# A change to a kernel

A Trainium2 kernel in raw Bass. Each change is traced through the code before it is run; then its result is given, and at the end why.

## The inputs

From the reference program:

~~~python
D_MODEL = 1024
BATCH = 1
SEQ = 1024
DEPTH = 1
M_WIDTH = D_MODEL // 2
M_HEADS = 4
M_HEAD_DIM = M_WIDTH // M_HEADS
M_CHUNK = 64
M_CONV = 4
N_WIDTH = D_MODEL - M_WIDTH
N_HEADS = 8
N_KV_GROUPS = 2
N_HEAD_DIM = N_WIDTH // N_HEADS
KV_WIDTH = N_KV_GROUPS * N_HEAD_DIM
CMP_BLOCK = 32
CMP_STRIDE = 16
CMP_HIDDEN = 2 * N_HEAD_DIM
SLC_BLOCK = 64
SLC_TOPK = 16
WINDOW = 512
NSA_Q_BLOCK = 32
ROPE_THETA = 10000.0
MOE_GROUPS = 4
EXPERTS_PER_GROUP = 8
N_EXPERTS = MOE_GROUPS * EXPERTS_PER_GROUP
TOP_K_IN_GROUP = 2
EXPERT_FF = D_MODEL // 2
MOE_ROW_BLOCK = 128
RMS_EPS = 1e-6
IN_WIDTHS = (M_WIDTH, M_WIDTH, M_WIDTH, M_WIDTH, M_HEADS, M_HEADS, N_WIDTH, KV_WIDTH, KV_WIDTH, KV_WIDTH, KV_WIDTH, KV_WIDTH, KV_WIDTH, 3 * N_HEADS)
IN_WIDTH = sum(IN_WIDTHS)
kernel_name = 'hybrid_mlstm_nsa_hmoe_block'
~~~

The reference program's inputs, by name, type and shape:

~~~text
x: float32 [1, 1024, 1024]
c: float32 [1, 1024]
positions: int32 [1, 1024]
ada_w: float32 [1, 1024, 6144]
ada_b: float32 [1, 6144]
norm_mix_pre: float32 [1, 1024]
norm_mix_post: float32 [1, 1024]
norm_ffn_pre: float32 [1, 1024]
norm_ffn_post: float32 [1, 1024]
w_in: float32 [1, 1024, 3360]
mlstm_conv_w: float32 [1, 4, 1024]
mlstm_gate_b: float32 [1, 8]
mlstm_head_norm: float32 [1, 512]
cmp_pe_k: float32 [1, 32, 64]
cmp_w1_k: float32 [1, 2048, 128]
cmp_w2_k: float32 [1, 128, 64]
cmp_pe_v: float32 [1, 32, 64]
cmp_w1_v: float32 [1, 2048, 128]
cmp_w2_v: float32 [1, 128, 64]
w_out: float32 [1, 1024, 1024]
router_grp_w: float32 [1, 1024, 4]
router_grp_b: float32 [1, 4]
router_exp_w: float32 [1, 1024, 32]
router_exp_b: float32 [1, 32]
expert_w1: float32 [1, 32, 1024, 512]
expert_w3: float32 [1, 32, 1024, 512]
expert_w2: float32 [1, 32, 512, 1024]
~~~

## The kernel

This version passes the check below. Parts that the changes do not touch are left out, as marked.

~~~python
from contextlib import ExitStack
import numpy as np
import concourse.bass as bass
from concourse import mybir
F32 = mybir.dt.float32
I32 = mybir.dt.int32
BF16 = mybir.dt.bfloat16
ALU = mybir.AluOpType
ACT = mybir.ActivationFunctionType
AX = mybir.AxisListType
P = 128
S = D = 1024
NT = S // P
KT = D // P
CH = S // 512
HD = 64
# ... lines 17 to 22 left out
NE = 32
# ... lines 24 to 28 left out
COS, SIN = 8192, 9216
CONV = 10240
MKT = 12294
# ... lines 32 to 34 left out
QT = RING0 + 8192
KSL, KWN, KCT = QT + 4096, QT + 5120, QT + 6144
VV = QT + 8224
MQT = VV + 2048
YM = MQT + 4096
SMALL = YM + 4096
WORDS = 53200
MH_SCALE = float(np.float32(P ** -0.5))
TWO_PI = 2 * np.pi
PI2_MID = float(np.round((TWO_PI - 6.28125) * 2 ** 21) / 2 ** 21)
PI2 = (6.28125, PI2_MID, TWO_PI - 6.28125 - PI2_MID)
# ... lines 46 to 53 stand in the diff
TWICE = ORDER.index(3)
assert ORDER[TWICE + 1] == NE
CAP_STEPS = (7, 14, 27)
# ... lines 57 to 61 left out
STEP_ROWS = [rows_of(place) for place in ORDER]
# ... lines 63 to 65 left out
    first, last = [], []
# ... lines 67 to 85 left out
OVER_FILLS = [[16 * fills[j] for j in slots] for slots in OVER_SLOT]
# ... lines 87 to 92 stand in the diff
    jobs += [("tok", t) for t in range(NT)] + [("kwn", c) for c in range(CH)] + ["gT"]
    for j in range(4):
        jobs += [("q", j, c) for c in range(CH)] + [("ada", 4)] * (j == 2)
    jobs += ["gcol", ("ada", 5)] + [(n, c) for n in ("kc", "ksl", "vc") for c in range(CH)] + [("ada", 6)]
    for j in range(4):
        jobs += [("mq", j, c) for c in range(CH)] + [("ada", 6 + j)] * (j > 0)
    for j in range(4):
        jobs += [("mk", j, c) for c in range(CH)] + [("ada", 10 + j)] * (j < 2)
    jobs += [("chid", 0), ("chid", 1), "kcmp", "vcmp"]
    jobs += [("mv", t) for t in range(NT)]
    jobs += [("S", 0), ("kr", 0)]
    for c in range(NT):
# ... lines 105 to 117 stand in the diff
    w_out = d["w_out"].rearrange("(k p) n -> p k n", p=P)
# ... lines 119 to 133 left out
IT_KWN, IT_NQ, IT_KC, IT_MQ, IT_MK, IT_MV, IT_MO = 4, 6, 7, 10, 12, 16, 19
# ... lines 135 to 141 stand in the diff
            return ctx.enter_context(nc.semaphore(name))
        arena = ctx.enter_context(nc.sbuf_tensor("arena", [P, WORDS], F32))
        ps = ctx.enter_context(nc.psum_tensor("ps", [P, 8, 512], F32))
        def view(at, *shape, parts=P):
            n = int(np.prod(shape))
            v = arena[0:parts, at:at + n]
            if len(shape) == 2:
                v = v.rearrange("p (a b) -> p a b", b=shape[1])
            if len(shape) == 3:
                v = v.rearrange("p (a b c) -> p a b c", b=shape[1], c=shape[2])
            return v
        small = [SMALL]
        def tiny(*shape, parts=P, dt=F32):
            at = small[0]
            small[0] += int(np.prod(shape))
            assert small[0] <= WORDS
            v = view(at, *shape, parts=parts)
            return v if dt is F32 else v.bitcast(dt)
# ... lines 160 to 164 left out
        ring = [view(RING0, KT, 512), view(RING0 + 4096, KT, 512), view(RING2, KT, 512)]
# ... lines 166 to 170 left out
        xn = view(XN, NT, D)
# ... lines 172 to 192 left out
        ident_b = tiny(P // 2).bitcast(BF16)
# ... lines 194 to 197 left out
        mod = tiny(48)
        scale1, shift1, scale2, shift2 = (tiny(KT) for _ in range(4))
# ... lines 200 to 216 left out
        eps_col = tiny(1)
# ... lines 218 to 232 left out
        d_old = nc.dram_tensor("d_old", (32, 1), F32).ap()
# ... lines 234 to 240 stand in the diff
        silu_c, ada_summed = sem("silu_c"), sem("ada_summed")
# ... lines 242 to 262 left out
        probs_T = [[view(MKT + 5120 + 512 * (2 * i + g), 512) for g in range(2)] for i in range(2)]
        out_T = [view(MKT + 7168 + 512 * k, 512) for k in range(2)]
        scaled = [view(KCT + 512 + 512 * k, 8, HD) for k in range(2)]
        mask_s, mask_w = view(10240, S), view(10240 + S, 640)
        ones_sq = view(MKT + 9472, P)
# ... lines 268 to 277 stand in the diff
        iota_b, iota128 = view(MKT + 10604, NB), view(MKT + 10476, P)
        iota32, iota8, iota4 = view(MKT + 10388, NE), view(MKT + 10420, 8), view(MKT + 10428, 4)
        iota8m, iota4m = view(MKT + 10432, 8), view(MKT + 10440, 4)
        iota_o = view(MKT + 10340, NOV)
        tile_no = view(MKT + 10460, 2 * NT)
        key_bias, pos_id = view(MKT + 10664, NE), view(MKT + 10700, 1)
        lane_hot = view(RING0, NT * P).bitcast(BF16).rearrange("p (n l) -> p n l", l=P)
# ... lines 285 to 292 stand in the diff
        row_f64, row_f32 = tiny(CAP_STEPS[2] - CAP_STEPS[0]), tiny(NE - CAP_STEPS[2] + CAP_STEPS[1] - CAP_STEPS[0])
# ... lines 294 to 309 left out
        rank, slot, far = (route(NT, NE) for _ in range(3))
# ... lines 311 to 315 left out
        key, place, shrink, cap, excess, over, over_inc, base, jump, ones32, own = (route(NE) for _ in range(11))
# ... lines 317 to 345 left out
        d_x2 = nc.dram_tensor("d_x2", (S, D), F32).ap()
        scale_f, shift_f = view(QT + 8192, KT), view(QT + 8200, KT)
        d_mod = nc.dram_tensor("d_mod", (4, D), F32).ap()
        d_xn = nc.dram_tensor("d_xn", (2 * S, D), F32).ap()
        d_y = nc.dram_tensor("d_y", (2 * S, D), F32).ap()
        scores_ready, row_max, probs_ready = sem("scores_ready"), sem("row_max"), sem("probs_ready")
        turn_done, turned_read = [[sem(f"{n}{g}") for g in range(2)] for n in ("turn_done", "turned_read")]
        pv_done, out_copied, heads_done = sem("pv_done"), sem("out_copied"), sem("heads_done")
# ... lines 354 to 361 stand in the diff
        x2_stored, x2_in = [sem(f"x2_stored{i}") for i in range(2)], [sem(f"x2_in{t}") for t in range(NT)]
# ... lines 363 to 370 left out
        mod_hop = sem("mod_hop")
# ... lines 372 to 378 stand in the diff
            return [0] if kind == "c" else list(range(max(0, t - 4) if kind == "w" else 0, t + 1))
# ... lines 380 to 444 left out
        def evacuate_turned(eng, copy, e, g):
            q = TURN[e[1:]]
            eng.wait_ge(turn_done[g], TURNED_AT[(e[1:], g)])
            if q >= 2:
                eng.wait_ge(pv_done, q - 1)
            copy(probs_T[q % 2][g], ps[:, 4 + g, :]).then_inc(turned_read[g], 1)
        def turned_at(k, rows):
# ... lines 452 to 470 stand in the diff
            ring_slot.append(slot_)
            ring_total[slot_] += 16 * len(pieces)
            ring_want.append(ring_total[slot_])
        def end_stage(eng, k):
            eng.drain().then_inc(stage_end[k], 1)
            eng.wait_ge(stage_end[k], 4)
        def chain(eng, step):
            count = [0]
            def link(ins):
                count[0] += 1
                ins.then_inc(step, 1)
                eng.wait_ge(step, count[0])
# ... lines 483 to 488 left out
        def _(sp):
            rows = [(0, "ada_b"), (48, "norm_mix_pre"), (56, "norm_mix_post"), (64, "norm_ffn_pre"),
                    (72, "norm_ffn_post"), (80, "c"), (88, "mlstm_head_norm")]
            for at_row, name in rows:
                src = d[name].rearrange("(r p) -> r p", p=P)
                sp.dma_start(vec[at_row:at_row + src.shape[0], :], src).then_inc(vec_in, 16)
            sp.dma_start(vec[92:124, :], d["mlstm_conv_w"].rearrange("j (r p) -> (j r) p", p=P)).then_inc(vec_in, 16)
            def load_ring(i):
                was, j = ring_before[i], ring_slot[i]
                if was in ada_of and ada_of[was] < 4:
                    sp.wait_ge(psum_ready, JOB[("adam", ada_of[was])] + 1)
                elif was in ada_of:
                    sp.wait_ge(ada_summed, ada_of[was] - 3)
                elif was is not None:
                    sp.wait_ge(psum_ready, JOB[last_job[was]] + 1)
                for col, part, src in ITEMS[i][1]:
                    if i == IT_CMP:
                        dst = view(RING2 + col, 16, P)
                    else:
                        dst = ring[j][:, :, col:col + src.shape[2]]
# ... lines 509 to 515 stand in the diff
                for a, n in enumerate("kv"):
                    src = d["cmp_pe_" + n].rearrange("(j o) d -> o d j", o=2)
                    for o in range(2):
                        sp.dma_start(pairs_kv[a][o * HD:(o + 1) * HD, S:S + 16], src[o]).then_inc(const_in, 16)
            sp.dma_start(w2c[:, 0, :], d["cmp_w2_k"]).then_inc(const_in, 16)
            sp.dma_start(w2c[:, 1, :], d["cmp_w2_v"]).then_inc(const_in, 16)
            sp.dma_start(gate_b, d["mlstm_gate_b"].broadcast_to([P, 8])).then_inc(const_in, 16)
            sp.dma_start(freq, d["rope_cols"]).then_inc(const_in, 16)
            sp.dma_start(pos_i, d["positions"].broadcast_to([P, S])).then_inc(const_in, 16)
            for i in range(5, IT_WOUT):
                load_ring(i)
            sp.wait_ge(psum_ready, JOB[("chid", 1)] + 1)
# ... lines 528 to 530 left out
            sp.dma_start(a_old, d_old.rearrange("r a -> a r").broadcast_to([P, 32])).then_inc(decay_in, 16)
# ... lines 532 to 548 left out
            def load_weight(j, n, e):
                src = d[f"expert_w{n}"][bass.ds(e, 1)]
                if n == 2:
                    sp.dma_start(w_down[j], src.rearrange("a (k p) n -> p (a k) n", p=P)).then_inc(w_in[j], 16)
                else:
                    sp.dma_start(w_up[j], src.rearrange("a (p k) n -> p (a k) n", p=P)).then_inc(w_in[j], 16)
            def load_static(v):
                n, q = LOADS[v]
                load_weight(SLOT_OF[LOADS[v]], n, PINNED[ORDER[q]])
# ... lines 558 to 566 left out
            for i, row in enumerate((gm_row, gf_row)):
# ... lines 568 to 596 stand in the diff
                n, q = LOADS[v]
                place = ORDER[q]
                e = sp.value_load(expert_at[place:place + 1, 0:1], min_val=0, max_val=NE - 1)
# ... lines 600 to 619 left out
            def load_residual(t):
                sp.dma_start(x2_back[t], d_x2[t * P:(t + 1) * P, :]).then_inc(x2_in[t], 16)
# ... lines 622 to 626 left out
            sp.wait_ge(y_stored[(NQ + 1) % 2], 16 * (sp_blocks // 2) + STORES[NQ + 1] - 8 * NE)
# ... lines 628 to 634 stand in the diff
                sp.wait_ge(g_done, t + 1)
# ... lines 636 to 638 left out
        def _(pool):
# ... lines 640 to 670 left out
            pool.wait_ge(psum_ready, JOB[("mv", NT - 1)] + 1)
# ... lines 672 to 678 left out
            nc.gpsimd.affine_select(out=mask_w[:, 0:P], in_=mask_w[:, 0:P], compare_op=ALU.is_gt, fill=NEG, base=0,
                                    pattern=[[1, P]], channel_multiplier=-1).then_inc(masks_in, 1)
            end_stage(pool, "C")
            link(nc.gpsimd.memset(ones_sq, 1.0))
            link(nc.gpsimd.memset(ones_b, 1.0))
            link(nc.gpsimd.memset(lower, 0.0))
            link(nc.gpsimd.affine_select(out=lower, in_=lower, compare_op=ALU.is_gt, fill=-1.0, base=0,
                                         pattern=[[1, P]], channel_multiplier=-1))
            for v_, n_, b_ in ((iota32, NE, 0), (iota8, 8, 0), (iota4, 4, 0), (iota8m, 8, -64), (iota4m, 4, -64),
# ... lines 688 to 694 left out
            for n in range(2):
                pool.wait_ge(ring_in[n], ring_want[IT_WOUT + n])
# ... lines 697 to 703 stand in the diff
            def gather_rows(q):
                rows, place = STEP_ROWS[q], ORDER[q]
# ... lines 706 to 710 left out
            def scatter_rows(q):
                rows, place, y = STEP_ROWS[q], ORDER[q], yo[q % 2]
                pool.wait_ge(yo_ready, q + 1)
                for width in parts_of(rows):
                    if width == P:
                        to, at_, y = d_y, row_tok[:, place:place + 1], yo[q % 2]
                    elif width == 64:
                        to, y = d_y.rearrange("r (a n) -> (r a) n", a=2), yo[q % 2][:, 0:512]
                        at_ = row_64[:, place - CAP_STEPS[0]:place - CAP_STEPS[0] + 1]
                    else:
                        to, y = d_y.rearrange("r (a n) -> (r a) n", a=4), yo[q % 2][:, 512:768]
                        j = place - CAP_STEPS[0] if rows == 96 else place - CAP_STEPS[2] + CAP_STEPS[1] - CAP_STEPS[0]
                        at_ = row_32[:, j:j + 1]
# ... lines 724 to 755 left out
        def _(act):
            link = chain(act, act_step)
            was_read(act, "vec")
            nc.scalar.activation(sc_rep, cols[:, 80:88].unsqueeze(2).broadcast_to([P, KT, 32]), ACT.Silu).then_inc(silu_c, 1)
# ... lines 760 to 766 stand in the diff
                                         accum_out=sum_sq[:, t:t + 1]).then_inc(sq_done, 1)
                act.wait_ge(norm_ms, c + 1)
                nc.scalar.activation(rstd[:, 4 * c:4 * c + 4], rstd[:, 4 * c:4 * c + 4], ACT.Sqrt).then_inc(norm_sqrt, 1)
# ... lines 770 to 776 left out
            for k in ON_ACT:
                for c in range(CH):
                    was_read(act, ("hT", c, k))
                nc.scalar.activation(hT[:, k, :], hT[:, k, :], ACT.Identity, scale=scale1[:, k:k + 1],
                                     bias=mod[:, k:k + 1]).then_inc(hT_act, 1)
# ... lines 782 to 884 left out
            for c in range(NT):
# ... lines 886 to 905 left out
                nc.scalar.activation(rs4[:, c % 2, :], ssq4[:, c % 2, :], ACT.Sqrt, scale=1.0 / P,
                                     bias=eps_col).then_inc(h_sqrt, 1)
            act.drain().then_inc(stage_end["C"], 1)
            for e in EVENTS:
                if e[0] == "scores":
# ... lines 911 to 917 left out
                    else:
                        n = key_count(t, kind)
                        for g in range(2):
                            act.wait_ge(row_max, u + g + 1)
                            p_ = probs[kind][g][h][:, 0:n]
                            nc.scalar.activation(p_, p_, ACT.Exp, scale=-1.0, bias=nmax[:, (u + g) % 8:(u + g) % 8 + 1],
                                                 accum_out=sums[:, t % 2, "csw".index(kind), 2 * h + g:2 * h + g + 1])\
# ... lines 925 to 927 left out
                if e[0] == "out_copy":
# ... lines 929 to 932 left out
                    nc.scalar.copy(out_T["sw".index(kind)], ps[:, 6, :]).then_inc(out_copied, 1)
# ... lines 934 to 970 stand in the diff
# ... lines 971 to 998 left out
            for j, t in enumerate(BY_PRODUCT):
                for k in range(2):
# ... lines 1001 to 1007 stand in the diff
                    act.wait_ge(g_summed, t // 2 + 1)
                    j = BY_PRODUCT.index(t)
                    return ps[:, 2 * j:2 * j + 2, :].rearrange("p a b -> p (a b)")
# ... lines 1011 to 1013 left out
            for t in range(NT):
# ... lines 1015 to 1018 left out
                nc.scalar.activation(junk_g, sum_of(t), ACT.Square, accum_out=sum_g[:, t % 2:t % 2 + 1]).then_inc(g_sq, 1)
                act.wait_ge(g_sq, t + 1)
                nc.scalar.activation(rs_g[:, t % 2:t % 2 + 1], sum_g[:, t % 2:t % 2 + 1], ACT.Sqrt, scale=1.0 / D,
                                     bias=eps_col).then_inc(g_sqrt, 1)
        @block.tensor
        def _(pe):
            def last_of(ins):
                ins.then_inc(psum_ready, 1)
# ... lines 1027 to 1269 left out
            def e_turn(t):
                for n, y in enumerate((ym, yn)):
                    b = claim(pe, ("yT", t, n))
                    for k in range(4):
                        last = nc.tensor.transpose(b[:, P * k:P * k + P], y[:, t, P * k:P * k + P], ident)
                    last_of(last)
# ... lines 1276 to 1282 stand in the diff
            def e_logits(t):
                b = claim(pe, ("lg", t))
                for k in range(KT):
                    if k % 4 == 0:
                        was_read(pe, ("xT2", t, k // 4))
                    last = nc.tensor.matmul(b[:, 0:36], h2T[:, k, :], w_router[:, k, :], start=(k == 0), stop=(k == KT - 1))
                last_of(last)
            def e_shift():
                pe.wait_ge(const_in, 208)
                pe.wait_ge(router_scaled, 2)
                b = claim(pe, "shift")
# ... lines 1294 to 1323 stand in the diff
            nc.tensor.matmul(b[:, 0:256], lower, hv, start=True, stop=True)
            last_of(nc.tensor.matmul(b[:, 256:512], ones_b, hv, start=True, stop=True))
# ... lines 1326 to 1426 left out
                    over_block(i, s)
# ... lines 1428 to 1434 stand in the diff
                                                start=(k == 0), stop=(k == 1))
                last.then_inc(g_summed, 1)
        @block.vector
        def _(dve):
# ... lines 1439 to 1654 left out
            for n_event, e in enumerate(EVENTS):
# ... lines 1656 to 1690 left out
                if e[0] == "out_turn":
# ... lines 1692 to 1700 left out
                    for k in (1, 0):
                        V.tensor_tensor(scaled[k], ps[:, 4 + k, :].rearrange("p (a n) -> p a n", n=HD),
                                        rsum[:, 1 + k, :].unsqueeze(2).broadcast_to([P, 8, HD]), ALU.mult).then_inc(outs_read[k], 1)
# ... lines 1704 to 1716 left out
            for edge in (64.0, 96.0):
# ... lines 1718 to 1773 stand in the diff
                return v.unsqueeze(2).broadcast_to([P, NT, n])
            def first_hot(onehot, index, values, best, eq, scratch, n, io, iom):
# ... lines 1776 to 1787 left out
            V.tensor_tensor(e2, m2, m1, ALU.subtract).then_inc(exp_args, 1)
# ... lines 1789 to 1859 left out
            read(V.tensor_tensor(row_tok, b[:, NB:2 * NB], tile_part, ALU.add), "table")
# ... lines 1861 to 1970 left out
~~~

## The check

Each version is built for the chip and then run in the instruction-level simulator with its race detector on. The run must end, and the outputs must be finite and agree with the reference within bounds. A version can fail by a data race, a semaphore race, a deadlock, NaN or inf, wrong values, a read of memory that it has not written, or a refusal by the build. The simulator fills memory that was never written with NaN and refuses most reads of bytes that still belong to an earlier tile.

## Change 1, to the kernel above

~~~diff
--- before.py
+++ after.py
@@ -46,8 +46,14 @@
 PI_IN = 3.1415925
 ROUND = 1.5 * 2 ** 23
 XN = MQT
-SLOT = [0, 4096, 8192, QT, QT + 4096, MQT, YM, MKT, MKT + 4096, MKT + 8192]
+SLOT = [0, QT, QT + 4096, MQT, YM, 4096, 8192, MKT, MKT + 4096, MKT + 8192]
 NS = 10
+PAIRS = NT // 2
+BY_NORM = [t for i in range(PAIRS) for t in (2 * i + 1, 2 * i)]
+NTH = {t: n for n, t in enumerate(BY_NORM)}
+PRODUCTS = (1, 6, 7, 5, 2, 4, 3)
+def product_at(i, m):
+    return 7 * i + PRODUCTS.index(m) + 1
 PINNED = (0, 16, 31)
 ORDER = [0, 27, 1, 28, 2, 29, 14, 7, 30, 15, 8, 16, 3, 32, 17, 9, 18, 19, 4, 10, 20, 21, 5, 11, 22, 23, 12, 6, 24, 25, 13, 26, 31]
 NQ = len(ORDER)
@@ -87,6 +93,10 @@
 STORES = [0, 0]
 for rows in STEP_ROWS:
     STORES.append(STORES[-2] + 16 * len(parts_of(rows)))
+TURN_BANKS = (1, 2, 3)
+P_BANK = {6: 6, 4: 6, 7: 7, 5: 0, 3: 0}
+def product_bank(i, m):
+    return P_BANK[m] if m in P_BANK else 4 + i % 2
 def job_list():
     jobs = ["vec"] + [("hT", 0, k) for k in range(KT)] + [("adam", 0)] + [("hT", 1, k) for k in range(4)]
     jobs += [("adam", 1)] + [("hT", 1, k) for k in range(4, KT)] + [("adam", 2), ("adam", 3), "ada03"]
@@ -105,13 +115,20 @@
         jobs += [("mo", c)]
         jobs += [("S", c + 1)] * (c + 1 < NT) + [("kr", c + 1)] * (c + 2 < NT) + [("num", c, p) for p in range(2)]
         jobs += [("kv", c, p) for p in range(2) if c + 1 < NT] + [("int", c, p) for p in range(2)]
-    jobs += [("yT", 0, 0), ("yT", 0, 1)]
-    for t in range(NT):
-        before = [("xT2", t - 1, 0), ("xT2", t - 1, 1)] if t else []
-        jobs += [("yT", t + 1, n) for n in range(2) if t + 1 < NT]
-        jobs += [("out", t, 0)] + before + [("out", t, 1)] + [("lg", t - 1) if t else "shift"]
-    jobs += [("xT2", NT - 1, 0), ("xT2", NT - 1, 1), ("lg", NT - 1), "rank", "table"]
-    return {n: i for i, n in enumerate(jobs)}
+    n_before = len(jobs)
+    jobs += [("yT", t, n) for t in range(2) for n in range(2)] + ["shift"]
+    for i in range(PAIRS + 1):
+        for t in (2 * i - 1, 2 * i - 2) if i else ():
+            jobs += [("xT2", t, 0), ("xT2", t, 1), ("lg", t)]
+        if i + 1 < PAIRS:
+            jobs += [("yT", t, n) for t in (2 * i + 2, 2 * i + 3) for n in range(2)]
+    jobs += ["rank", "table"]
+    place, used = {}, [0] * 8
+    for i, n in enumerate(jobs):
+        b = i % 8 if i < n_before else TURN_BANKS[(i - n_before) % len(TURN_BANKS)]
+        place[n] = (b, used[b])
+        used[b] += 1
+    return {n: i for i, n in enumerate(jobs)}, place
 def ring_items(d):
     w_in = d["w_in"].rearrange("(k p) n -> p k n", p=P)
     ada = d["ada_w"].rearrange("(k p) n -> p k n", p=P)
@@ -135,7 +152,7 @@
 IT_ADA = {0: 0, 1: 1, 2: 2, 3: 3, 4: 5, 5: 8, 6: 9, 7: 11, 8: 13, 9: 14, 10: 15, 11: 17}
 IT_CMP, IT_WOUT = 18, 20
 def build(nc, d, out):
-    JOB = job_list()
+    JOB, PLACE = job_list()
     ITEMS = ring_items(d)
     with ExitStack() as ctx:
         def sem(name):
@@ -234,7 +251,7 @@
         psum_ready = sem("psum_ready")
         bank_read = [sem(f"bank_read{i}") for i in range(8)]
         ring_in = [sem(f"ring_in{i}") for i in range(3)]
-        vec_in, x_in, const_in = sem("vec_in"), [sem(f"x_in{t}") for t in range(NT)], sem("const_in")
+        vec_in, tile_in, const_in = sem("vec_in"), [sem(f"tile_in{t}") for t in range(NT)], sem("const_in")
         pool_const, masks_in = sem("pool_const"), sem("masks_in")
         sq_done, norm_ms, norm_sqrt, xn_done = sem("sq_done"), sem("norm_ms"), sem("norm_sqrt"), sem("xn_done")
         mod_ready = sem("mod_ready")
@@ -268,10 +285,15 @@
         lower, ones_b = (view(MKT + 9600 + 64 * i, P // 2).bitcast(BF16) for i in range(2))
         E0 = MKT
         xt = [view(E0 + D * i, D) for i in range(2)]
-        yT = [view(E0 + D * (2 + i), KT, P) for i in range(2)]
-        y_row, junk_e = view(E0 + 4 * D, D), view(E0 + 5 * D, D)
-        xn2 = [view(E0 + D * (6 + i), D) for i in range(2)]
-        h2T = view(E0 + 8 * D, KT, P)
+        yT = [view(E0 + D * (2 + i), KT, P) for i in range(4)]
+        y_row = [view(E0 + D * (6 + i), D) for i in range(2)]
+        xn2 = [view(6656, D), view(E0 + 8704, D)]
+        h2T = view(5632, KT, P)
+        junk_e = view(7680, 512)
+        s1, s2, s4 = (view(4096 + 512 * i, 4, P) for i in range(3))
+        t1 = [view(COS + 512 * k, 512) for k in range(4)]
+        t2 = [view(at_, 512) for at_ in (E0 + 8192, MKT + 10702, MKT + 11214, MKT + 11726)]
+        t4 = [view(10240 + 512 * k, 512) for k in range(4)]
         logits = view(MKT + 9728, NT, 36)
         w_router = view(MKT + 10016, KT, 36)
         b_router = view(MKT + 10304, 36)
@@ -285,8 +307,8 @@
         tok_hot = view(RING0 + 2 * NT * P, 2 * NT * NB).bitcast(BF16).rearrange("p (n a b) -> p n a b", a=2, b=NB)
         pair_cmp = view(RING0, NE, NE)
         gm_row, gf_row = view(VV, D), view(VV + D, D)
-        ys, y_base, rs_y, xs_, rs_x = tiny(2), tiny(1), tiny(1), tiny(1), tiny(2)
-        w_shift = view(E0 + 7 * D, KT, 36)
+        ys, y_base, rs_y, xs_, rs_x = tiny(2, 2), tiny(2), tiny(2), tiny(2), tiny(2)
+        w_shift = view(6656, KT, 36)
         gates2 = tiny(2, NT)
         row_tok = tiny(NB, dt=I32)
         row_f = tiny(NB)
@@ -354,8 +376,10 @@
         out_turned, outs_read = sem("out_turned"), [sem(f"outs_read{k}") for k in range(2)]
         wout_scaled, xt_in = sem("wout_scaled"), [sem(f"xt_in{i}") for i in range(2)]
         rows_in, router_scaled, x2_half = sem("rows_in"), sem("router_scaled"), sem("x2_half")
-        y_sq, y_sqrt, x2_done = sem("y_sq"), sem("y_sqrt"), sem("x2_done")
-        x_sq, x_sqrt, xn2_done = sem("x_sq"), sem("x_sqrt"), sem("xn2_done")
+        y_sqrt, x2_done = sem("y_sqrt"), sem("x2_done")
+        x_sqrt, xn2_done = sem("x_sqrt"), sem("xn2_done")
+        p_done, p1_out, u_done, c_done = sem("p_done"), sem("p1_out"), sem("u_done"), sem("c_done")
+        s_ready, t_ready, t4_ready = sem("s_ready"), sem("t_ready"), sem("t4_ready")
         xn_stored = [sem(f"xn_stored{i}") for i in range(2)]
         exp_args, exps_done, hots_ready, slots_hot, toks_hot = sem("exp_args"), sem("exps_done"), sem("hots_ready"), sem("slots_hot"), sem("toks_hot")
         w_in = [sem(f"w_in{j}") for j in range(NS)]
@@ -372,7 +396,6 @@
         stage_f = sem("stage_f")
         idx_seen, store_seen = sem("idx_seen"), sem("store_seen")
         row_f_ready, parts_in, parts_ready = sem("row_f_ready"), sem("parts_in"), sem("parts_ready")
-        y_in = [sem(f"y_in{i}") for i in range(NT)]
         g_scaled, g_added, g_sq, g_sqrt, g_done = (sem(n) for n in ("g_scaled", "g_added", "g_sq", "g_sqrt", "g_done"))
         out_stored, g_normed, g_summed, gate_diag = sem("out_stored"), sem("g_normed"), sem("g_summed"), sem("gate_diag")
         def key_blocks(t, kind):
@@ -452,19 +475,19 @@
             per = 4 if rows > 64 else 8
             return ps[:, k // per, rows * (k % per):rows * (k % per) + rows]
         def bank(name):
-            return ps[:, JOB[name] % 8, :]
+            return ps[:, PLACE[name][0], :]
         def claim(eng, name):
-            j = JOB[name]
-            if j >= 8:
-                eng.wait_ge(bank_read[j % 8], j // 8)
+            b, n = PLACE[name]
+            if n:
+                eng.wait_ge(bank_read[b], n)
             return bank(name)
         def ready(eng, name):
             eng.wait_ge(psum_ready, JOB[name] + 1)
             return bank(name)
         def read(ins, name):
-            ins.then_inc(bank_read[JOB[name] % 8], 1)
+            ins.then_inc(bank_read[PLACE[name][0]], 1)
         def was_read(eng, name):
-            eng.wait_ge(bank_read[JOB[name] % 8], JOB[name] // 8 + 1)
+            eng.wait_ge(bank_read[PLACE[name][0]], PLACE[name][1] + 1)
         ring_total, ring_want, ring_slot, ring_before = [0, 0, 0], [], [], []
         for i, (slot_, pieces) in enumerate(ITEMS):
             ring_before.append(max([n for n in range(i) if ring_slot[n] == slot_], default=None))
@@ -509,7 +532,7 @@
                     with nc.allow_non_contiguous_dma(reason="gate weights are 8 and 24 columns"):
                         sp.dma_start(dst, src).then_inc(ring_in[j], 16)
             for t in range(NT):
-                sp.dma_start(xn[:, t, :], d["x"][t * P:(t + 1) * P, :]).then_inc(x_in[t], 16)
+                sp.dma_start(xn[:, t, :], d["x"][t * P:(t + 1) * P, :]).then_inc(tile_in[t], 16)
             for i in range(5):
                 load_ring(i)
             with nc.allow_non_contiguous_dma(reason="small gate weights and columns, once"):
@@ -568,29 +591,37 @@
                 sp.dma_start(row, d_mod[2 + i:3 + i, :].broadcast_to([P, D])).then_inc(rows_in, 16)
             for t in range(2):
                 sp.dma_start(xt[t], d["x"][t * P:(t + 1) * P, :]).then_inc(xt_in[t], 16)
-            for v in range(5):
+            for v in range(3):
                 load_static(v)
-            for t in range(NT):
-                sp.wait_ge(x2_done, t + 1)
-                sp.dma_start(d_x2[t * P:(t + 1) * P, :], xt[t % 2]).then_inc(x2_stored[t % 2], 16)
-                sp.wait_ge(xn2_done, t + 1)
-                sp.dma_start(d_xn.rearrange("(k s) n -> s k n", k=2)[t * P:(t + 1) * P],
-                             xn2[t % 2].unsqueeze(1).broadcast_to([P, 2, D])).then_inc(xn_stored[t % 2], 16)
-                if t + 2 < NT:
-                    sp.wait_ge(x2_stored[t % 2], 16 * (t // 2) + 16)
+            for i in range(PAIRS):
+                tiles = (2 * i + 1, 2 * i)
+                for t in tiles:
+                    sp.wait_ge(x2_done, NTH[t] + 1)
+                    sp.dma_start(d_x2[t * P:(t + 1) * P, :], xt[t % 2]).then_inc(x2_stored[t % 2], 16)
+                if i == PAIRS - 1:
+                    sp.wait_ge(p_done, 7 * PAIRS)
+                    load_static(6)
+                for t in tiles:
+                    sp.wait_ge(xn2_done, NTH[t] + 1)
+                    sp.dma_start(d_xn.rearrange("(k s) n -> s k n", k=2)[t * P:(t + 1) * P],
+                                 xn2[t % 2].unsqueeze(1).broadcast_to([P, 2, D])).then_inc(xn_stored[t % 2], 16)
+                for t in tiles if i + 1 < PAIRS else ():
+                    sp.wait_ge(x2_stored[t % 2], 16 * i + 16)
                     sp.wait_ge(psum_ready, JOB[("xT2", t, 1)] + 1)
                     sp.dma_start(xt[t % 2], d["x"][(t + 2) * P:(t + 3) * P, :]).then_inc(xt_in[t % 2], 16)
-                if t == NT - 2:
+                if i == PAIRS - 2:
                     sp.wait_ge(psum_ready, JOB[("yT", NT - 1, 1)] + 1)
-                    load_static(5)
-                    load_static(6)
-            sp.wait_ge(psum_ready, JOB[("xT2", NT - 1, 1)] + 1)
+                    load_static(3)
+                    load_static(4)
             for s in range(2):
-                sp.wait_ge(x2_stored[s], 16 * NT // 2)
+                sp.wait_ge(x2_stored[s], 16 * PAIRS)
+            load_static(8)
+            sp.wait_ge(psum_ready, JOB[("xT2", 2 * PAIRS - 2, 1)] + 1)
             load_static(7)
+            sp.wait_ge(psum_ready, JOB[("lg", 2 * PAIRS - 2)] + 1)
             for s in range(2):
-                sp.wait_ge(xn_stored[s], 16 * NT // 2)
-            load_static(8)
+                sp.wait_ge(xn_stored[s], 16 * PAIRS)
+            load_static(5)
             sp.wait_ge(stage_end["E"], 4)
             sp.wait_ge(table_ready, 1)
             for v in range(NS - 1, len(LOADS)):
@@ -628,7 +659,7 @@
             sp.sem_inc(store_seen, 1)
             for t in range(NT):
                 for k, y in enumerate((y1, y2)):
-                    sp.dma_start(y[t], d_y[(k * NT + t) * P:(k * NT + t + 1) * P, :]).then_inc(y_in[t], 16)
+                    sp.dma_start(y[t], d_y[(k * NT + t) * P:(k * NT + t + 1) * P, :]).then_inc(tile_in[t], 16)
                 if t >= 2:
                     load_residual(t)
             for t in range(NT):
@@ -697,7 +728,19 @@
                 for k in range(4):
                     w = ring[n][:, k, :]
                     nc.gpsimd.tensor_scalar(w, w, cols[:, 88 + k:89 + k], None, ALU.mult).then_inc(wout_scaled, 1)
+            pool.wait_ge(wout_scaled, 8)
+            for k in range(4):
+                nc.gpsimd.tensor_tensor(t1[k], ring[1][:, k, :], ring[0][:, k, :], ALU.subtract).then_inc(t_ready, 1)
+            for k in range(4):
+                pool.wait_ge(t_ready, k + 1)
+                nc.gpsimd.tensor_tensor(t2[k], ring[1][:, 4 + k, :], t1[k], ALU.subtract).then_inc(t_ready, 1)
+            for k in range(4):
+                w = ring[1][:, k, :]
+                nc.gpsimd.tensor_tensor(w, ring[1][:, 4 + k, :], w, ALU.subtract).then_inc(t_ready, 1)
             end_stage(pool, "D")
+            for k in range(4):
+                pool.wait_ge(t_ready, 4 + k + 1)
+                nc.gpsimd.tensor_tensor(t4[k], ring[0][:, 4 + k, :], t2[k], ALU.subtract).then_inc(t4_ready, 1)
             for s in range(2):
                 pool.wait_ge(xn_stored[s], 16 * NT // 2)
             end_stage(pool, "E")
@@ -760,7 +803,7 @@
             nc.scalar.activation(sc_col, cols[:, 80:88], ACT.Silu).then_inc(silu_c, 1)
             for c in range(CH):
                 for t in range(4 * c, 4 * c + 4):
-                    act.wait_ge(x_in[t], 16)
+                    act.wait_ge(tile_in[t], 16)
                     if t >= 2:
                         act.wait_ge(sq_done, t - 1)
                     nc.scalar.activation(junk[:, t % 2, :], xn[:, t, :], ACT.Square,
@@ -934,37 +977,60 @@
             act.drain().then_inc(stage_end["D"], 1)
             def e_turned(t):
                 b = ready(act, ("yT", t, 0))
-                if t >= 2:
-                    act.wait_ge(psum_ready, JOB[("out", t - 2, 1)] + 1)
-                read(nc.scalar.copy(yT[t % 2][:, 0:4, :], b.rearrange("p (k n) -> p k n", n=P)), ("yT", t, 0))
+                if t >= 4:
+                    act.wait_ge(p_done, 7 * (t // 2 - 1))
+                read(nc.scalar.copy(yT[t % 4][:, 0:4, :], b.rearrange("p (k n) -> p k n", n=P)), ("yT", t, 0))
             def e_router(t):
                 b = ready(act, ("xT2", t, 0))
-                if t >= 1:
-                    act.wait_ge(psum_ready, JOB[("lg", t - 1)] + 1)
+                if NTH[t]:
+                    act.wait_ge(psum_ready, JOB[("lg", BY_NORM[NTH[t] - 1])] + 1)
                 last = nc.scalar.copy(h2T[:, 0:4, :], b.rearrange("p (k n) -> p k n", n=P))
                 read(last, ("xT2", t, 0))
+            def keep_first(i):
+                act.wait_ge(p_done, product_at(i, 1))
+                if i:
+                    act.wait_ge(x2_done, 2 * i)
+                nc.scalar.copy(y_row[0][:, 512:1024], ps[:, product_bank(i, 1), :]).then_inc(p1_out, 1)
+            def square(src, t, n):
+                link(nc.scalar.activation(junk_e, src, ACT.Square, accum_out=ys[:, t % 2, n:n + 1]))
+            def row_norm(t, n):
+                o = t % 2
+                link(nc.scalar.activation(y_base[:, o:o + 1], ys[:, o, 1 - n:2 - n], ACT.Identity, scale=1.0 / D, bias=eps_col))
+                nc.scalar.activation(rs_y[:, o:o + 1], ys[:, o, n:n + 1], ACT.Sqrt, scale=1.0 / D,
+                                     bias=y_base[:, o:o + 1]).then_inc(y_sqrt, 1)
+            def square_x(t):
+                act.wait_ge(x2_done, NTH[t] + 1)
+                if t >= 2:
+                    act.wait_ge(x_sqrt, NTH[t] - 1)
+                    act.wait_ge(xn_stored[t % 2], 16 * (t // 2))
+                link(nc.scalar.activation(xn2[t % 2], xt[t % 2], ACT.Square, accum_out=xs_[:, t % 2:t % 2 + 1]))
+                nc.scalar.activation(rs_x[:, t % 2:t % 2 + 1], xs_[:, t % 2:t % 2 + 1], ACT.Sqrt, scale=1.0 / D, bias=eps_col).then_inc(x_sqrt, 1)
             e_turned(0)
-            for t in range(NT):
-                if t + 1 < NT:
-                    e_turned(t + 1)
-                if t:
-                    act.wait_ge(x2_done, t)
-                    act.wait_ge(x_sq, t)
-                for n in range(2):
-                    b = ready(act, ("out", t, n))
-                    nc.scalar.activation(junk_e[:, 512 * n:512 * n + 512], b, ACT.Square, accum_out=ys[:, n:n + 1]).then_inc(y_sq, 1)
-                    act.wait_ge(y_sq, 2 * t + n + 1)
-                    if n == 0:
-                        link(nc.scalar.activation(y_base, ys[:, 0:1], ACT.Identity, scale=1.0 / D, bias=eps_col))
-                        if t:
-                            e_router(t - 1)
-                nc.scalar.activation(rs_y, ys[:, 1:2], ACT.Sqrt, scale=1.0 / D, bias=y_base).then_inc(y_sqrt, 1)
-                act.wait_ge(x2_done, t + 1)
-                nc.scalar.activation(junk_e, xt[t % 2], ACT.Square, accum_out=xs_).then_inc(x_sq, 1)
-                if t == NT - 1:
-                    e_router(t)
-                act.wait_ge(x_sq, t + 1)
-                nc.scalar.activation(rs_x[:, t % 2:t % 2 + 1], xs_, ACT.Sqrt, scale=1.0 / D, bias=eps_col).then_inc(x_sqrt, 1)
+            e_turned(1)
+            for i in range(PAIRS):
+                a, b = 2 * i, 2 * i + 1
+                keep_first(i)
+                if i:
+                    e_router(b - 2)
+                    e_router(a - 2)
+                act.wait_ge(c_done, 3 * i + 1)
+                square(y_row[1][:, 512:1024], b, 1)
+                if i + 1 < PAIRS:
+                    e_turned(a + 2)
+                act.wait_ge(p_done, product_at(i, 2))
+                square(ps[:, product_bank(i, 2), :], a, 0)
+                if i + 1 < PAIRS:
+                    e_turned(b + 2)
+                act.wait_ge(c_done, 3 * i + 2)
+                square(y_row[1][:, 0:512], b, 0)
+                row_norm(b, 0)
+                act.wait_ge(c_done, 3 * i + 3)
+                square(y_row[0][:, 512:1024], a, 1)
+                row_norm(a, 1)
+                square_x(b)
+                square_x(a)
+            e_router(NT - 1)
+            e_router(NT - 2)
             act.wait_ge(exp_args, 1)
             nc.scalar.activation(dg, dg, ACT.Exp).then_inc(exps_done, 1)
             nc.scalar.activation(e2, e2, ACT.Exp).then_inc(exps_done, 1)
@@ -1001,7 +1067,7 @@
                     nc.scalar.activation(diag_g[:, j, k, :], ident, ACT.Copy, scale=gates2[:, k, t:t + 1]).then_inc(gate_diag, 1)
             act.drain().then_inc(stage_f, 1)
             def scale_first(t):
-                act.wait_ge(y_in[t], 32)
+                act.wait_ge(tile_in[t], 48)
                 nc.scalar.activation(y1[t], y1[t], ACT.Copy, scale=gates2[:, 0, t:t + 1]).then_inc(g_scaled, 1)
             def sum_of(t):
                 if t in BY_PRODUCT:
@@ -1276,7 +1342,7 @@
             def e_turn_x(t):
                 for n in range(2):
                     b = claim(pe, ("xT2", t, n))
-                    pe.wait_ge((x2_half, x2_done)[n], t + 1)
+                    pe.wait_ge((x2_half, x2_done)[n], NTH[t] + 1)
                     for k in range(4):
                         last = nc.tensor.transpose(b[:, P * k:P * k + P], xt[t % 2][:, P * (4 * n + k):P * (4 * n + k) + P], ident)
                     last_of(last)
@@ -1294,30 +1360,73 @@
                 for k in range(KT):
                     last = nc.tensor.matmul(b[:, 0:36], ones_sq, w_shift[:, k, :], start=(k == 0), stop=(k == KT - 1))
                 last_of(last)
+            def e_product(i, m):
+                a, c = yT[2 * (i % 2)], yT[2 * (i % 2) + 1]
+                low, high = slice(0, 4), slice(4, 8)
+                left, right = {1: (a[:, low], ring[0][:, low]), 2: (a[:, high], ring[0][:, high]), 3: (s4, ring[1][:, high]),
+                               4: (c[:, high], t4), 5: (s1, t1), 6: (s2, t2), 7: (c[:, low], ring[1][:, low])}[m]
+                if m == 1:
+                    was_read(pe, ("yT", 2 * i, 0))
+                    if i >= 2:
+                        pe.wait_ge(x2_done, 2 * (i - 1))
+                if m == 2:
+                    was_read(pe, ("yT", 2 * i, 1))
+                    pe.wait_ge(p1_out, i + 1)
+                if m == 3:
+                    pe.wait_ge(s_ready, 4 * i + 4)
+                    pe.wait_ge(c_done, 3 * i + 1)
+                if m == 4:
+                    was_read(pe, ("yT", 2 * i + 1, 1))
+                    pe.wait_ge(u_done, 2 * i + 1)
+                    pe.wait_ge(t4_ready, 4)
+                if m == 5:
+                    pe.wait_ge(s_ready, 4 * i + 1)
+                    if i:
+                        pe.wait_ge(c_done, 3 * i)
+                if m == 6:
+                    pe.wait_ge(s_ready, 4 * i + 2)
+                    if i:
+                        pe.wait_ge(c_done, 3 * i - 1)
+                if m == 7:
+                    pe.wait_ge(s_ready, 4 * i + 3)
+                    if i:
+                        pe.wait_ge(u_done, 2 * i)
+                b = ps[:, product_bank(i, m), :]
+                for k in range(4):
+                    rhs = right[k] if isinstance(right, list) else right[:, k, :]
+                    last = nc.tensor.matmul(b, left[:, k, :], rhs, start=(k == 0 and m not in (2, 3)), stop=(k == 3),
+                                            skip_group_check=(m in (2, 3)))
+                last.then_inc(p_done, 1)
             pe.wait_ge(heads_done, NT - 1)
             pe.wait_ge(out_copied, 2 * NT)
             e_turn(0)
             pe.wait_ge(stage_end["D"], 4)
-            pe.wait_ge(wout_scaled, 8)
-            for t in range(NT):
-                if t + 1 < NT:
-                    e_turn(t + 1)
-                for n in range(2):
-                    was_read(pe, ("yT", t, n))
-                for n in range(2):
-                    b = claim(pe, ("out", t, n))
-                    w = ring[n]
-                    for k in range(KT):
-                        last = nc.tensor.matmul(b, yT[t % 2][:, k, :], w[:, k, :], start=(k == 0), stop=(k == KT - 1))
-                    last_of(last)
-                    if t and n == 0:
-                        e_turn_x(t - 1)
-                    if t and n == 1:
-                        e_logits(t - 1)
-                    if t == 0 and n == 1:
-                        e_shift()
-            e_turn_x(NT - 1)
-            e_logits(NT - 1)
+            e_turn(1)
+            e_shift()
+            for i in range(PAIRS + 1):
+                if i < PAIRS:
+                    e_product(i, 1)
+                    e_product(i, 6)
+                if i:
+                    e_turn_x(2 * i - 1)
+                if i < PAIRS:
+                    e_product(i, 7)
+                if i:
+                    e_logits(2 * i - 1)
+                    e_turn_x(2 * i - 2)
+                if i < PAIRS:
+                    e_product(i, 5)
+                if i:
+                    e_logits(2 * i - 2)
+                if i + 1 < PAIRS:
+                    e_turn(2 * i + 2)
+                if i < PAIRS:
+                    e_product(i, 2)
+                if i + 1 < PAIRS:
+                    e_turn(2 * i + 3)
+                if i < PAIRS:
+                    e_product(i, 4)
+                    e_product(i, 3)
             pe.wait_ge(hots_ready, 1)
             b = claim(pe, "rank")
             hv = hots.rearrange("p t e -> p (t e)")
@@ -1428,7 +1537,7 @@
             pe.drain().then_inc(stage_f, 1)
             pe.wait_ge(gate_diag, 8)
             for j, t in enumerate(BY_PRODUCT):
-                pe.wait_ge(y_in[t], 32)
+                pe.wait_ge(tile_in[t], 48)
                 for n in range(2):
                     for k, y in enumerate((y1, y2)):
                         last = nc.tensor.matmul(ps[:, 2 * j + n, :], diag_g[:, j, k, :], y[t][:, 512 * n:512 * n + 512],
@@ -1718,56 +1827,106 @@
                 link(V.scalar_tensor_tensor(part_of_4, pos_id, edge, part_of_4, ALU.is_ge, ALU.add))
             def e_turned(t):
                 b = ready(dve, ("yT", t, 1))
-                if t >= 2:
-                    dve.wait_ge(psum_ready, JOB[("out", t - 2, 1)] + 1)
-                read(V.tensor_copy(yT[t % 2][:, 4:8, :], b.rearrange("p (k n) -> p k n", n=P)), ("yT", t, 1))
+                if t >= 4:
+                    dve.wait_ge(p_done, 7 * (t // 2 - 1))
+                read(V.tensor_copy(yT[t % 4][:, 4:8, :], b.rearrange("p (k n) -> p k n", n=P)), ("yT", t, 1))
             def e_router(t):
                 b = ready(dve, ("xT2", t, 1))
-                if t >= 1:
-                    dve.wait_ge(psum_ready, JOB[("lg", t - 1)] + 1)
+                if NTH[t]:
+                    dve.wait_ge(psum_ready, JOB[("lg", BY_NORM[NTH[t] - 1])] + 1)
                 last = V.tensor_copy(h2T[:, 4:8, :], b.rearrange("p (k n) -> p k n", n=P))
                 read(last, ("xT2", t, 1))
             def e_logits(t):
                 b = ready(dve, ("lg", t))
                 read(V.scalar_tensor_tensor(logits[:, t, :], b[:, 0:36], rs_x[:, t % 2:t % 2 + 1], b_router, ALU.mult, ALU.add), ("lg", t))
-            e_turned(0)
-            dve.wait_ge(const_in, 208)
-            V.tensor_tensor(w_shift, w_router, mod[:, 24:32].unsqueeze(2).broadcast_to([P, KT, 36]), ALU.mult).then_inc(router_scaled, 1)
-            dve.wait_ge(router_scaled, 1)
-            V.tensor_tensor(w_router, w_router, scale2.unsqueeze(2).broadcast_to([P, KT, 36]), ALU.mult).then_inc(router_scaled, 1)
-            dve.wait_ge(rows_in, 32)
-            for t in range(NT):
-                if t + 1 < NT:
-                    e_turned(t + 1)
-                if t:
-                    e_router(t - 1)
-                dve.wait_ge(y_sqrt, t + 1)
-                link(V.reciprocal(rs_y, rs_y))
+            def left_sums(i):
+                a, c = yT[2 * (i % 2)], yT[2 * (i % 2) + 1]
+                for t in (2 * i, 2 * i + 1):
+                    was_read(dve, ("yT", t, 0))
+                was_read(dve, ("yT", 2 * i + 1, 1))
+                if i:
+                    dve.wait_ge(p_done, product_at(i - 1, 5))
+                V.tensor_tensor(s1, c[:, 0:4], c[:, 4:8], ALU.add).then_inc(s_ready, 1)
+                dve.wait_ge(s_ready, 4 * i + 1)
+                V.tensor_tensor(s2, s1, a[:, 0:4], ALU.subtract).then_inc(s_ready, 1)
+                V.tensor_tensor(c[:, 0:4], a[:, 0:4], c[:, 0:4], ALU.subtract).then_inc(s_ready, 1)
+            def last_left_sum(i):
+                dve.wait_ge(s_ready, 4 * i + 3)
+                was_read(dve, ("yT", 2 * i, 1))
+                if i:
+                    dve.wait_ge(p_done, product_at(i - 1, 3))
+                V.tensor_tensor(s4, yT[2 * (i % 2)][:, 4:8], s2, ALU.subtract).then_inc(s_ready, 1)
+            def product(i, m):
+                dve.wait_ge(p_done, product_at(i, m))
+                return ps[:, product_bank(i, m), :]
+            def add_x(t):
+                y, o = y_row[t % 2], t % 2
+                dve.wait_ge(y_sqrt, NTH[t] + 1)
+                link(V.reciprocal(rs_y[:, o:o + 1], rs_y[:, o:o + 1]))
                 for n in range(2):
                     half = slice(512 * n, 512 * n + 512)
-                    read(V.scalar_tensor_tensor(y_row[:, half], ready(dve, ("out", t, n)), rs_y, gm_row[:, half],
-                                                ALU.mult, ALU.mult), ("out", t, n))
+                    src = y[:, half] if t % 2 or n else ps[:, product_bank(t // 2, 2), :]
+                    link(V.scalar_tensor_tensor(y[:, half], src, rs_y[:, o:o + 1], gm_row[:, half], ALU.mult, ALU.mult))
                 dve.wait_ge(xt_in[t % 2], 16 * (t // 2) + 16)
                 for n in range(2):
                     half = slice(512 * n, 512 * n + 512)
-                    was_read(dve, ("out", t, n))
-                    V.tensor_tensor(xt[t % 2][:, half], xt[t % 2][:, half], y_row[:, half], ALU.add).then_inc((x2_half, x2_done)[n], 1)
-                if t == NT - 1:
-                    e_router(t)
-                if t == 0:
-                    b = ready(dve, "shift")
-                    read(V.tensor_tensor(b_router, b[:, 0:36], b_router, ALU.add), "shift")
-                    was_read(dve, "shift")
-                dve.wait_ge(x_sqrt, t + 1)
+                    V.tensor_tensor(xt[t % 2][:, half], xt[t % 2][:, half], y[:, half], ALU.add).then_inc((x2_half, x2_done)[n], 1)
+            def normed_x(t):
+                dve.wait_ge(x_sqrt, NTH[t] + 1)
                 rs = rs_x[:, t % 2:t % 2 + 1]
                 link(V.reciprocal(rs, rs))
                 if t >= 2:
                     dve.wait_ge(xn_stored[t % 2], 16 * (t // 2))
                 V.tensor_scalar(xn2[t % 2], xt[t % 2], rs, None, ALU.mult).then_inc(xn2_done, 1)
-                if t:
-                    e_logits(t - 1)
+            e_turned(0)
+            e_turned(1)
+            left_sums(0)
+            last_left_sum(0)
+            dve.wait_ge(const_in, 208)
+            V.tensor_tensor(w_shift, w_router, mod[:, 24:32].unsqueeze(2).broadcast_to([P, KT, 36]), ALU.mult).then_inc(router_scaled, 1)
+            dve.wait_ge(router_scaled, 1)
+            V.tensor_tensor(w_router, w_router, scale2.unsqueeze(2).broadcast_to([P, KT, 36]), ALU.mult).then_inc(router_scaled, 1)
+            b = ready(dve, "shift")
+            read(V.tensor_tensor(b_router, b[:, 0:36], b_router, ALU.add), "shift")
+            was_read(dve, "shift")
+            dve.wait_ge(rows_in, 32)
+            for i in range(PAIRS):
+                a, b = 2 * i, 2 * i + 1
+                u2, u3 = y_row[0][:, 512:1024], y_row[1][:, 0:512]
+                dve.wait_ge(p1_out, i + 1)
+                V.tensor_tensor(u2, product(i, 6), u2, ALU.add).then_inc(u_done, 1)
+                if i:
+                    e_router(b - 2)
+                    e_logits(b - 2)
+                dve.wait_ge(u_done, 2 * i + 1)
+                V.tensor_tensor(u3, product(i, 7), u2, ALU.add).then_inc(u_done, 1)
+                if i:
+                    e_router(a - 2)
+                dve.wait_ge(u_done, 2 * i + 2)
+                V.tensor_tensor(y_row[1][:, 512:1024], product(i, 5), u3, ALU.add).then_inc(c_done, 1)
+                if i:
+                    e_logits(a - 2)
+                if i + 1 < PAIRS:
+                    e_turned(a + 2)
+                    e_turned(b + 2)
+                    left_sums(i + 1)
+                dve.wait_ge(c_done, 3 * i + 1)
+                V.tensor_tensor(u3, product(i, 4), u3, ALU.add).then_inc(c_done, 1)
+                dve.wait_ge(c_done, 3 * i + 2)
+                add_x(b)
+                V.tensor_tensor(u2, product(i, 3), u2, ALU.add).then_inc(c_done, 1)
+                dve.wait_ge(c_done, 3 * i + 3)
+                add_x(a)
+                if i + 1 < PAIRS:
+                    last_left_sum(i + 1)
+                normed_x(b)
+                normed_x(a)
+            e_router(NT - 1)
             e_logits(NT - 1)
+            e_router(NT - 2)
+            e_logits(NT - 2)
             was_read(dve, ("lg", NT - 1))
+            was_read(dve, ("lg", NT - 2))
             lg = logits[:, :, 0:4]
             le = logits[:, :, 4:36].rearrange("p t (g e) -> p t g e", g=4)
             def over_last(v, n):
~~~

### Trace

1. Hunks in order.
- `SLOT` is reordered; `PAIRS`, `BY_NORM` (1,0,3,2,5,4,7,6), `NTH` and `product_at` are new.
- `TURN_BANKS` (1,2,3) and `product_bank` (4/5, 6, 7, 0) are new. `job_list` also returns `PLACE`.
- `x_in` and `y_in` merge into `tile_in`.
- E-stage buffers: four `yT`, two `y_row`; `xn2`, `h2T`, `w_shift` and `junk_e` move; `s1,s2,s4,t1,t2,t4` are new; the `ys` family is widened.
- Semaphores `p_done,p1_out,u_done,c_done,s_ready,t_ready,t4_ready` replace `y_sq,x_sq`.
- `claim/read/was_read` use `PLACE`.
- SP: load and store order. Pool: weight combinations. ACT, PE, DVE: E-stage rewritten as seven products per tile pair. F-stage waits become 48.

2. Is the algebra right? A11, A12 are the halves of `a`; A21, A22 those of `c`. s1=A21+A22, s2=s1−A11, s3 (in `c` low)=A11−A21, s4=A12−s2. On the right, t1=B12−B11, t2=B22−t1, T3=B22−B12 written into `ring[1]` low, t4=B21−t2. P2 accumulates on P1 (C11). u2=P1+P6, u3=u2+P7, C22=u3+P5, C21=u3+P4 (t4 carries the sign). P3 accumulates on P5 in bank 0, so `product(i, 3)` plus u2 is u2+P5+P3=C12. All four blocks agree.

3. Do the `start` flags hold? m=2 and m=3 have no start. Bank 4+i%2 sees only P1 then P2, and bank 0 only P5 then P3; transposes use 1,2,3. By the Trainium skill's PSUM page a start clears bits only in its own bank, so both sums survive.

4. Bank reuse. P5 of pair i+1 waits `c_done` 3i+3, after the read of P5+P3. P6 waits 3i+2, after P4's read. P7 waits `u_done` 2i+2, the read of P7. P4 waits `u_done` 2i+1, the read of P6. P1 for i=2 waits `x2_done` 2, so pair 0's `add_x` has read bank 4. P2 waits `p1_out`, P3 waits `c_done` 3i+1. Each reader is covered.

5. Does the order of `psum_ready` match? The list has yT 0, yT 1, shift, yT 2, yT 3, then xT2(1), lg 1, xT2(0), lg 0, yT 4, yT 5. PE issues `e_turn(0)`, `e_turn(1)`, `e_shift`, turns 2 and 3, then at i=1 `e_turn_x(1)`, `e_logits(1)`, `e_turn_x(0)`, `e_logits(0)`, turns 4 and 5. At i=4: xT2(7), lg 7, xT2(6), lg 6. These match; products count on `p_done` in the order 1,6,7,5,2,4,3 of `PRODUCTS`.

6. Deadlock, pair 0: PE runs P1, P6, P7, P5 once `s_ready` reaches 3. ACT gives `p1_out` 1; DVE gives u_done 1, 2 and c_done 1. P2 needs p1_out 1, P4 needs u_done 1 and t4_ready 4 (Pool, after stage D), P3 needs s_ready 4 and c_done 1. DVE's `left_sums(1)` needs yT(3,0), which ACT copies after P2; PE issues turn 3 after P2 without needing DVE beyond its bank reads. At i=1 the turns of 4 and 5 are copied after `p_done` 7, already reached. At i=3, DVE skips the next-pair work and ends with the last routers. No cycle appears.

7. `tile_in[t]`: one x load gives 16, and two y loads bring 48. The later wait asks the full total, and the 16 wait is long past before SP loads y. No increment is ambiguous.

8. Pool's in-place T3 write of `ring[1][:, k]`: the t2 loop waited `t_ready` up to 4, so every t1 read of that row is complete. PE reads after `stage_end["D"]` 4.

9. Static loads. Slot 8 (MKT+4096..8192) covers yT[2..3] and both `y_row`; SP has waited `p_done` 28 and all `x2_stored`. Slot 7 (MKT..4096) waits xT2(6,1) and earlier `xn2_done` 8. Slot 6 (8192..12288) holds t1 and t4, behind `p_done` 28. Slot 5 (4096..8192) waits lg 6 and `xn_stored`. These are covered. Tenants of the low words before stage E and the position of RING0 stand partly in left-out lines.

10. Addresses at MKT=E0, in words: xt 0..2048, yT 2048..6144, y_row 6144..8192, t2[0] 8192..8704. `xn2[1]` is `view(E0 + 8704, D)`, that is 8704..9728. Who else lives there? `ones_sq = view(MKT + 9472, P)` is 9472..9600, and `lower, ones_b = (view(MKT + 9600 + 64 * i, P // 2)...` are 9600..9664 and 9664..9728. All three lie inside `xn2[1]`. The old `xn2[1]` was 7168..8192 and the old `h2T` ended at 9216, so neither touched them. `logits` begin at 9728 and survive.

11. Are the constants dead before `xn2[1]` is written? `ones_sq`: its printed reader is `e_shift`, and DVE waits for "shift" before the first product sum, hence before any `x2_done`; ACT's `square_x(1)` waits `x2_done` 1. Closed for that one. `lower` and `ones_b` are read after the whole pair loop: `nc.tensor.matmul(b[:, 0:256], lower, hv, ...)` and `ones_b`, behind `hots_ready`.

12. Are they rewritten? The printed writers are Pool's `memset(ones_b, 1.0)`, `memset(lower, 0.0)` and the `affine_select`, between `end_stage(pool, "C")` and "D". Then ACT's `activation(xn2[t % 2], xt[t % 2], ACT.Square...)` and DVE's `V.tensor_scalar(xn2[t % 2], xt[t % 2], rs, ...)` overwrite the region for t=1,3,5,7. After "D" Pool's printed work is t4, the `xn_stored` waits and `end_stage(pool, "E")`; nothing restores them.

13. Is it a race instead? Pool's writes precede stage_end D and the overwrite follows it. PE's read follows `hots_ready`, DVE work placed after the logits, later than `normed_x(7)` on that engine. The order looks complete, so the stale contents are read deterministically.

14. What does PE read? `lower` and `ones_b` are then columns 896..1023 of tile 7's normed rows, fp32 words taken as bf16 pairs. The low half of each word is 16 mantissa bits; as bf16 its exponent is all ones with chance about 1/256. `lower` has 64×128=8192 such halves, about 32 of them NaN or inf; `ones_b` has as many. Each stationary column contracts over 128 partitions, and NaN times zero, like inf times zero, is NaN. So the rank product in PSUM holds NaN in some of its rows, almost surely. Without NaN the ranks would still be meaningless. They feed the slots and the row table, whose details are partly left out.

15. Weighing: the schedule, banks and algebra close. The overlap of `xn2[1]` with `lower` and `ones_b` is certain on every schedule. The first sign should be non-finite values in the rank product, ahead of wrong rows or an index out of range downstream. NaN is the forecast; finite wrong values are the next candidate.

Verdict before the run: it produces NaN or inf (chance of passing: 4 in 100).

### Result

The version produced NaN or inf.

~~~text
NonfiniteError: arena has 39 nan elements, 0.238037109375%
~~~

## Trying a fix

Steps 10 to 14 found it: the 39 nan elements are 0.238037109375% of 16384, one 128 by 128 bf16 operand, fitting `lower` or `ones_b` under `xn2[1]`. The repair needs `xn2[1]` elsewhere; repacking the E-stage buffers leaves all three constants intact.

~~~diff
--- before.py
+++ after.py
@@ -288,8 +288,8 @@
         yT = [view(E0 + D * (2 + i), KT, P) for i in range(4)]
         y_row = [view(E0 + D * (6 + i), D) for i in range(2)]
-        xn2 = [view(6656, D), view(E0 + 8704, D)]
-        h2T = view(5632, KT, P)
-        junk_e = view(7680, 512)
-        s1, s2, s4 = (view(4096 + 512 * i, 4, P) for i in range(3))
+        xn2 = [view(6144 + D * i, D) for i in range(2)]
+        h2T = view(5120, KT, P)
+        junk_e = view(E0 + 9216, 256).bitcast(BF16)
+        s1, s2, s4 = (view(at_, 4, P) for at_ in (4096, 4608, E0 + 8704))
         t1 = [view(COS + 512 * k, 512) for k in range(4)]
         t2 = [view(at_, 512) for at_ in (E0 + 8192, MKT + 10702, MKT + 11214, MKT + 11726)]
~~~

The low words 4096..8192 now hold `s1`, `s2`, `h2T` and both `xn2`; `s4` and a bf16 `junk_e` end at E0 + 9472, where `ones_sq` begins. The existing waits of `load_static(5)` cover the low range. Discarded squares lose precision, while `accum_out` stays fp32. Remaining risks are an unseen tenant of E0 + 8704..9472 and a later fault that the NaN hid; both look smaller than the chance of a pass. Chance of passing: 82 in 100.

The patched version passed the check.

The pass bears out the overlap as the fault, and the patch cures it: `xn2[1]` no longer shares words with `ones_sq`, `lower` or `ones_b`, and no wait was added. The try says that the repair needs `xn2[1]` elsewhere; moving `lower` and `ones_b` to free words instead would end the overlap too. The patch gives up fp32 for the discarded squares. The four moves ran only together, so none is proven alone, and the patched version was not run on a chip. Left-out tenants of E0 + 8704..9472 stay unread.

## Why change 1 failed

The rule that decides the case, that a buffer must not cover constants still to be read, follows from the code's addresses and the order of its reads. In the earlier kernel `xn2[1]` ended at word 8192 after `MKT` and `h2T` at 9216, which left the constants alone. A chip would be harmed too: the overwrite precedes the read by semaphore order, so the ranks are meaningless.

The trace in hindsight. Steps 10 to 14 decided it: the overlap at 9600 to 9728, the reads behind `hots_ready`, and the estimate of about 32 bad halves. Step 15 has one false point: "the first sign should be non-finite values in the rank product". The message reports NaN in `arena`, which points to the SBUF operand rather than the PSUM product. Step 9 left the earlier tenants of the low words and the position of RING0 to omitted lines, and step 12 relied on the printed writers alone. The patched version keeps the new product scheme, so the result also supports steps 2 to 8 under the simulator.

To carry over. When a scratch buffer is moved inside a hand-addressed arena, compare its word range with every other view there, and for each overlap ask whether either view still has a read of its old contents after the other's first write, with no refill in between, and whether the waits keep the two uses apart.
